# A change to a kernel

A Trainium2 kernel in raw Bass. Each change is traced through the code before it is run; then its result is given, and at the end why.

## The inputs

From the reference program:

~~~python
D_MODEL = 1024
BATCH = 1
SEQ = 512
DEPTH = 2
PLE_DIM = 256
N_EVEN = (DEPTH + 1) // 2
N_ODD = DEPTH // 2
DA_HEADS = 4
DA_HEAD_DIM = 64
DA_V_DIM = 2 * DA_HEAD_DIM
DA_QK_WIDTH = DA_HEADS * 2 * DA_HEAD_DIM
DA_WIDTH = DA_HEADS * DA_V_DIM
HG_HEADS = 4
HG_KDIM = 128
HG_VDIM = 128
HG_KWIDTH = HG_HEADS * HG_KDIM
HG_WIDTH = HG_HEADS * HG_VDIM
HG_CHUNK = 64
DL_HEADS = 16
DL_HEAD_DIM = D_MODEL // DL_HEADS
DL_PAIRS = ((128, 1), (512, 4), (2048, 16))
FFN_DIM = 4 * D_MODEL
ROPE_THETA = 500000.0
ROT_DIM = 64 // 4
ALPHA = (2 * DEPTH) ** 0.25
BETA = (8 * DEPTH) ** -0.25
LN_EPS = 1e-5
Q_BLOCK = 128
DEPTH_2 = 1
GRID_W = 64
N_MEM = 256
EPS = 1e-6
ATT_HEADS = 8
ATT_KV_HEADS = 2
ATT_HEAD_DIM = 64
ATT_WIDTH = ATT_HEADS * ATT_HEAD_DIM
KV_WIDTH = ATT_KV_HEADS * ATT_HEAD_DIM
ROPE_THETA_2 = 10000.0
SGU_GROUPS = 4
SGU_WIDTH = 512
SGU_GROUP_CH = SGU_WIDTH // SGU_GROUPS
SGU_CHUNK = 128
IN_COLS = ATT_WIDTH + 2 * KV_WIDTH + 2 * SGU_WIDTH + 2 * D_MODEL
TOP_K = 2
def setup_inputs(seed=0):
    out = dict(first_inputs(seed))
    for name, value in second_inputs(seed + 1).items():
        if name != "x":
            out[name + "_2"] = value
    return out
def setup_inputs(seed=0):
    import zlib
    import numpy as np
    out = dict(_drawn_inputs(seed))
    spreads = {}
    factors = {'da_lambda': 7.727,
     'da_subln_g': 7.756,
     'hg_lb_logits': 8.0,
     'hg_norm_g': 7.515,
     'ple_norm_g': 3.038,
     'g_q_2': 8.0,
     'g_k_2': 5.934,
     'sgu_ln_b_2': 5.336,
     'g_cross_2': 3.749,
     'g_mem_2': 2.675,
     'b_rg_2': 35.388,
     'b_re_2': 39.403}
    for name, (base, spread) in spreads.items():
        noise = np.random.default_rng([zlib.crc32(name.encode()), seed]).standard_normal(out[name].shape)
        drawn = base * np.exp(spread * noise) if base else spread * noise
        out[name] = __import__('jax').numpy.asarray(drawn.astype(out[name].dtype))
    for name, factor in factors.items():
        out[name] = (out[name] * factor).astype(out[name].dtype)
    return out
~~~

## The kernel

This version passes the check below. Parts that the changes do not touch are left out, as marked.

~~~python
import itertools
import numpy as np
import concourse.bass as bass
from concourse import mybir
from contextlib import ExitStack
F32 = mybir.dt.float32
F32R = mybir.dt.float32r
U32 = mybir.dt.uint32
ACT = mybir.ActivationFunctionType
ALU = mybir.AluOpType
AX = mybir.AxisListType
P = 128
S = 512
NT = S // P
D = 1024
# ... lines 16 to 21 left out
N_EXPERTS = 16
D_EXPERT = 512
HALF = 512
SLOTS = 4
PIECE = 1024
LOOK = 3
# ... lines 28 to 30 left out
C_IDENT = 0
C_CAUSAL = C_IDENT + P
C_DILATED = C_CAUSAL + S
C_PAIR = C_DILATED + S
C_COS1 = C_PAIR + P
C_SIN1 = C_COS1 + NT * 8
# ... lines 37 to 46 stand in the diff
R_PLACE = R_TILE + ALL_TILES
R_TOKEN = R_PLACE + P
R_ALL = R_TOKEN + 2 * NT
def routing_constants():
# ... lines 51 to 58 left out
def shape_constants():
# ... lines 60 to 73 left out
    rows, cols = (np.arange(S) // 64).astype(np.float32), (np.arange(S) % 64).astype(np.float32)
# ... lines 75 to 82 left out
        self.chunk0, self.kc, self.width, self.banks, self.toks = chunk0, kc, width, banks, toks
        self.ready = ready or {}
        self.after = None
# ... lines 86 to 89 left out
class Plan:
    def __init__(self):
        self.groups, self.n_pieces, self.n_banks, self.done, self.freed = [], 0, 0, [], []
        self.before = []
    def place(self, body, trips=1):
        dn, db = sum(len(g.srcs) for g in body), sum(g.banks for g in body)
        first = True
        for _ in range(trips):
            for g in body:
                if first:
                    g.g, g.n, g.b, g.dn, g.db, g.dg = (
                        len(self.groups), self.n_pieces, self.n_banks, dn, db, len(body))
                    g.set0 = 4 * (g.g % 2)
                self.groups.append(g)
                for j in range(len(g.srcs)):
                    last = j == len(g.srcs) - 1
                    used = sum(1 for s, _ in self.done if s == "piece_used")
                    self.done.append(("bank_full", self.n_banks + g.banks) if last else ("piece_used", used + 1))
                self.n_pieces += len(g.srcs)
                self.n_banks += g.banks
            first = False
        return body
    def seal(self):
# ... lines 113 to 116 left out
        last = {}
# ... lines 118 to 122 left out
class Steps:
    def __init__(self, eng, sem):
        self.eng, self.sem, self.n, self.i, self.stride = eng, sem, 0, None, 0
    def mark(self, ins):
        self.n += 1
        ins.then_inc(self.sem, 1)
        return self.n
    def wait(self, n=None):
        self.eng.wait_ge(self.sem, at(self.n if n is None else n, self.stride, self.i))
    def do(self, ins):
        self.mark(ins)
        self.wait()
# ... lines 135 to 139 left out
def bass_two_blocks(nc, t, consts, route_consts, tokens, slot_y, out):
    ctx = ExitStack()
    with ctx:
        def sb(name, shape, dt=F32):
            return ctx.enter_context(nc.sbuf_tensor(name, shape, dt))
        sems = {}
        def sem(name):
            if name not in sems:
                sems[name] = ctx.enter_context(nc.semaphore(name.replace(".", "_")))
            return sems[name]
# ... lines 150 to 152 left out
        xt_h, xt_l = sb("xt_h", [P, 8, S], F32R), sb("xt_l", [P, 8, S], F32R)
        products_only = ExitStack()
        ht_h, ht_l = (products_only.enter_context(nc.sbuf_tensor(n, [P, 8, S], F32R)) for n in ("ht_h", "ht_l"))
        products_only.close()
        spare = sb("spare", [P, 2 * 8 * S])
        XT, HT = (xt_h, xt_l), (ht_h, ht_l)
        X = sb("X", [P, NT, D])
        cst = sb("cst", [P, C_ALL])
        small = sb("small", [P, 768])
        stat = sb("stat", [P, 160])
        def sb_in(stack, name, shape, dt=F32):
            return stack.enter_context(nc.sbuf_tensor(name, shape, dt))
# ... lines 165 to 168 left out
        gated, value_ = sb("gated", [P, HALF]), sb("value", [P, HALF])
        tile_expert = sb("tile_expert", [P, ALL_TILES], mybir.dt.int32)
        token_of = sb("token_of", [P, ALL_TILES], U32)
        slot_of = sb("slot_of", [P, 2, NT], U32)
        hid_h, hid_l = sb("hid_h", [P, 4, P], F32R), sb("hid_l", [P, 4, P], F32R)
        slot_in, slot_out = sb("slot_in", [P, 2, D]), sb("slot_out", [P, 2, D])
# ... lines 175 to 178 left out
        r_tmp = sb_in(routing_only, "r_tmp", [P, 512])
# ... lines 180 to 186 left out
        in_place = sb_in(routing_only, "in_place", [P, 2 * NT, P], F32R)
        routing_only.close()
        back = sb("back", [P, NT, 2, D])
        banks = ctx.enter_context(nc.psum_tensor("bank", [P, 8, HALF], F32))
        bank = [banks[:, b, :] for b in range(8)]
# ... lines 192 to 198 left out
        ident = cst[:, C_IDENT:C_IDENT + P]
# ... lines 200 to 212 left out
        one_lb = small[:, 676:680]
        nlam = small[:, 680:681]
        lam_t = small[:, 682:684]
        eps1, eps2 = small[:, 684:685], small[:, 685:686]
        row_sum = small[:, 712:720].rearrange("p (s c) -> p s c", c=2)
        sums = small[:, 748:764].rearrange("p (s c) -> p s c", c=2)
        inverse = small[:, 732:748].rearrange("p (h s c) -> p h s c", h=2, c=2)
# ... lines 220 to 225 stand in the diff
        rs = stat[:, 96:128]
        ms = stat[:, 128:160]
        plan = Plan()
        def pieces(w, c0, n=HALF, kc=2):
# ... lines 230 to 244 left out
        def ffn_groups(layer, hid0):
# ... lines 246 to 249 left out
            def down(half):
# ... lines 251 to 297 left out
        wd = t["w_down_2"][0].rearrange("e (j p) n -> e j p n", p=P)
        def slot_group(kind, w, banks):
            g = Group(kind, [lambda e, j=j: w[e, j] for j in range(4)], "slot", None, banks=len(banks))
            g.bank = banks
            return g
        def tile_groups():
            return [slot_group("gate", wg, (0,)), slot_group("up", wu, (1,)), slot_group("down", wd, (3, 4))]
        tile_first = plan.place(tile_groups()[:2])
        tile_1, tile_2 = plan.place(tile_groups()), plan.place(tile_groups())
# ... lines 307 to 313 stand in the diff
            name, base = plan.done[n]
            if i is None:
                return sem(name), base
            name1, nxt = plan.done[n + dn]
# ... lines 318 to 329 left out
        def raw_of(n):
            if n < first_expert_piece:
                return w_raw[:, n % SLOTS, :]
            r = (n - first_expert_piece) % RAWS
            if r < SLOTS:
                return w_raw[:, r, :]
            return spare[:, (r - SLOTS) * PIECE:(r - SLOTS + 1) * PIECE]
        def raw_landed(n, dn, i):
            if n < first_expert_piece:
# ... lines 339 to 344 stand in the diff
        HQ, HF, LF = area(0, 4, S), area(2048, 4, S), area(4096, 4, S)
        HI, HG = area(6144, NT, HALF), area(8192, NT, HALF)
        SGF, SGQ = area(10240, 4, S), area(12288, 4, S)
        SGG = spare[:, 6144:8192].rearrange("p (t d) -> p t d", t=NT)
        DMID, DEND, EB, QD, KD, KE = (area(12288 + 512 * k, S) for k in range(6))
        KET, AM, QA, QB = (area(12288 + 512 * k, S) for k in range(6, 10))
# ... lines 351 to 369 left out
        GA, GB = (area(13312, NT, HALF), area(2048, NT, HALF)), area(4096, NT, D)
# ... lines 371 to 466 left out
        def of_tile(step, base, t_, i):
            return at(step * t_ + base, 2 * step, i)
        def moved(name, t_, i):
            return sem(f"{name}{t_ % 2}"), at(16 * (t_ // 2 + 1), 16, i)
        @block.sync
        def _(sp):
            def load(g, i=None):
                for j, piece in enumerate(g.srcs):
                    n = g.n + j
                    if n >= SLOTS:
                        sp.wait_ge(sem("w_lo"), at(n - SLOTS + 1, g.dn, i))
                    dst = w_raw[:, n % SLOTS, :].rearrange("p (c n) -> p c n", c=g.kc)
                    sp.dma_start(dst, piece(i)).then_inc(w_loaded[n % SLOTS], 16)
            sp.dma_start(ident, consts[:, C_IDENT:C_IDENT + P]).then_inc(sem("ident_in"), 16)
            x_v = t["x"][0].rearrange("(t p) d -> t p d", p=P)
            for i in range(NT):
                sp.dma_start(X[:, i, :], x_v[i]).then_inc(sem(f"x_in{i}"), 16)
# ... lines 484 to 500 left out
            for i in range(NT):
                sp.wait_ge(sem("src_ready"), src.start["moe"] + i + 1)
                sp.dma_start(tokens.rearrange("(t p) d -> t p d", p=P)[i], xn[:, i, :]).then_inc(sem("tokens_out"), 16)
            sp.wait_ge(sem("tiles_known"), 1)
            def expert_of(t_, i):
                where = tile_expert[0:1, t_:t_ + 1] if i is None else tile_expert[0:1, bass.ds(2 * i + t_, 1)]
                return sp.value_load(where, min_val=0, max_val=N_EXPERTS - 1)
            def load_pieces(g, expert, i=None):
                for j, piece in enumerate(g.srcs):
                    n = g.n + j
                    src_ap = piece(expert)
                    if n >= first_expert_piece + RAWS:
                        sp.wait_ge(sem("w_lo"), at(n - RAWS + 1, g.dn, i))
                    sp.dma_start(raw_of(n), src_ap).then_inc(raw_landed(n, g.dn, i)[0], 16)
            def load_tile(groups, t_, i=None):
                own_expert, last_expert = expert_of(t_, i), expert_of(t_ - 1, i)
                load_pieces(groups[0], own_expert, i)
                load_pieces(groups[1], own_expert, i)
                load_pieces(groups[2], last_expert, i)
            sp.wait_ge(sem("w_lo"), first_expert_piece)
# ... lines 521 to 536 stand in the diff
            for i in range(NT):
                sp.wait_ge(sem("src_ready"), src.start["final"] + i + 1)
                sp.dma_start(out_v[i], X[:, i, :]).then_inc(sem("stored"), 16)
            sp.wait_ge(sem("stored"), 16 * NT)
        @block.gpsimd
        def _(pool):
            def load(dst, src_ap, name, **kw):
                pool.dma_start(dst, src_ap, **kw).then_inc(sem(name), 16)
# ... lines 545 to 580 left out
            load(rt_raw[:, :, 0:4], t["w_rg_2"][0].rearrange("(c p) g -> p c g", p=P), "router_in")
            load(rt_raw[:, :, 4:20], t["w_re_2"][0].rearrange("(c p) g -> p c g", p=P), "router_in")
            load(moe_gain[:, :], row(t["g_moe_2"][0]), "gain_a")
            load(rc[:, :], route_consts, "route_in")
# ... lines 585 to 598 stand in the diff
                    pool.indirect_dma_start(back[:, i, k, :], None, slot_y,
                                            bass.IndirectOffsetOnAxis(slot_of[:, k, i:i + 1], 0))\
                        .then_inc(sem(f"back{i}"), 16)
        gain_a = {"ln1_0": 32, "ln2_0": 64, "ln1_1": 96, "ln2_1": 128, "m2": 144, "moe": 160}
        @block.scalar
        def _(act):
# ... lines 605 to 607 left out
            def split(n, i, dn):
                if n >= plan.n_pieces:
                    return
                act.wait_ge(*raw_landed(n, dn, i))
                if n >= SLOTS:
                    act.wait_ge(*used(n - SLOTS, i, dn))
                nc.scalar.copy(w_h[:, n % SLOTS, :], raw_of(n)).then_inc(sem("w_hi"), 1)
            def split_for(g, i=None):
                for j in range(len(g.srcs)):
                    if i is not None or g.n + LOOK + j < first_expert_piece or g.n >= first_expert_piece:
                        split(g.n + LOOK + j, i, g.dn)
# ... lines 619 to 631 left out
            def attention(name, steps, probs, pt, ot_dst=None, extra=None):
                s0, n = un.start[name], len(steps)
                per = n // ot_chunks.get(name, 1)
                def exps(k):
# ... lines 636 to 640 left out
                    for c in range(2):
                        p = probs[:, k % 3, c, 0:w.keys]
                        act.wait_ge(sem("at_max"), 2 * (s0 + k) + c + 1)
                        nc.scalar.activation(p, p if w.mask is not None else bank[2 * (k % 2) + c][:, 0:w.keys], ACT.Exp,
                                             scale=1.0 if w.mask is None else -1.0, bias=neg_max[:, k % 4, c:c + 1],
# ... lines 646 to 653 left out
                def out_chunk(hp):
                    act.wait_ge(sem("ot_done"), hp + 1)
                    nc.scalar.copy(ot_dst[0][:, hp, :], bank[O_BANK][:, :]).then_inc(sem("ot_hi"), 1)
# ... lines 657 to 665 left out
            def pairs(name, steps, probs, pt, work):
                s0, n, h0, o0 = un.start[name], len(steps), pair_start[name], ot.start[name]
                def exps(k):
# ... lines 669 to 673 left out
                    for c in range(2):
                        p = probs[:, k % 3, c, 0:w.keys]
                        act.wait_ge(sem("at_max"), 2 * (s0 + k) + c + 1)
                        nc.scalar.activation(p, p if w.mask is not None else bank[2 * (k % 2) + c][:, 0:w.keys], ACT.Exp,
                                             scale=1.0 if w.mask is None else -1.0, bias=neg_max[:, k % 4, c:c + 1],
# ... lines 679 to 729 left out
                    act.wait_ge(sem("bank_full"), g.b + i + 1)
# ... lines 731 to 764 left out
                        act.wait_ge(sem("bank_full"), at(g.b + m + 1, g.db, i))
# ... lines 766 to 782 left out
                    act.wait_ge(sem("bank_full"), g.b + i + 1)
# ... lines 784 to 835 left out
                act.wait_ge(sem("bank_full"), m0_hf.b + h + 1)
# ... lines 837 to 839 left out
                act.wait_ge(sem("bank_full"), m0_hq.b + h + 1)
# ... lines 841 to 853 left out
                    act.wait_ge(sem("bank_full"), g.b + i + 1)
# ... lines 855 to 859 left out
                act.wait_ge(sem("bank_full"), m0_hg.b + i + 1)
# ... lines 861 to 878 left out
            for k, g in enumerate(seq):
                split_rest(g) if k == 0 else split_for(g)
                if 1 <= k <= 4:
                    dst = l_qt if k <= 2 else l_kt
# ... lines 883 to 898 left out
                    act.wait_ge(sem("bank_full"), g.b + i + 1)
                    nc.scalar.activation(dst[:, i, :], bank[g.set0 + i][:, :], ACT.Gelu_apprx_tanh)\
                        .then_inc(sem("freed_by_act"), 1)
            def gate(k):
                g = m2_gates[k]
                dst = GA[k] if k < 2 else GB[:, :, (k - 2) * HALF:(k - 1) * HALF]
                for i in range(NT):
                    act.wait_ge(sem("bank_full"), g.b + i + 1)
# ... lines 907 to 947 left out
            def cross_square(i):
                square_tile("cross", X[:, i, :], i, (sem("bank_free"), plan.freed[m2_out[1].g][1] - 3 + i))
# ... lines 950 to 966 left out
            def take(g, dst, scale, n):
                for m in range(4):
                    act.wait_ge(sem("bank_full"), g.b + m + 1)
# ... lines 970 to 982 left out
            for i in range(NT):
                square_tile("moe", X[:, i, :], i, (sem("bank_free"), plan.freed[c_o[1].g][1] - 3 + i), moe_junk[:, :])
                if i >= 2:
                    router_tile(i - 2)
            router_tile(2)
            router_tile(3)
            act.wait_ge(sem("rt.g"), 1)
# ... lines 990 to 1001 stand in the diff
                nc.scalar.copy(xs_h[:, t_ % 2, 4 * half:4 * half + 4, :],
                               bank[5 + half][:, :].rearrange("p (c s) -> p c s", c=4)).then_inc(sem("m_xhi"), 1)
            def output(t_, half, g, i=None):
                act.wait_ge(sem("bank_full"), at(g.b + half + 1, g.db, i))
                if half == 0 and t_ >= 2:
                    act.wait_ge(*moved("y_stored", t_ - 2, i))
                nc.scalar.copy(slot_out[:, t_ % 2, half * HALF:(half + 1) * HALF], bank[3 + half][:, :])\
                    .then_inc(sem("m_out"), 1)
            def store(t_, i=None):
# ... lines 1011 to 1029 stand in the diff
                for half in range(2):
                    output(t_, half, down, i)
                store(t_, i)
            for half in range(2):
                slots_hi(0, half)
            expert_tile(tile_first, 0)
            expert_tile(tile_1, 1)
            expert_tile(tile_2, 2)
# ... lines 1038 to 1047 stand in the diff
                    own.wait()
                own.do(nc.scalar.activation(w_raw[:, 0, :], X[:, i, :], ACT.Square, accum_out=ms[:, i:i + 1]))
                nc.scalar.activation(sd[:, i:i + 1], ms[:, i:i + 1], ACT.Sqrt, bias=eps2, scale=1.0 / D)\
                    .then_inc(sem("final_root"), 1)
        @block.vector
        def _(dve):
            own = Steps(dve, sem("dve_step"))
            V = nc.vector
            def tell(sem_, n=1):
                own.wait()
                dve.sem_inc(sem_, n)
            def split(n, i, dn):
                if n >= plan.n_pieces:
                    return
                dve.wait_ge(sem("w_hi"), at(n + 1, dn, i))
                s_ = n % SLOTS
                V.tensor_tensor(w_l[:, s_, :], raw_of(n), w_h[:, s_, :].bitcast(F32), ALU.subtract)\
                    .then_inc(sem("w_lo"), 1)
            def split_for(g, i=None):
                for j in range(len(g.srcs)):
                    if i is not None or g.n + LOOK + j < first_expert_piece or g.n >= first_expert_piece:
                        split(g.n + LOOK + j, i, g.dn)
# ... lines 1070 to 1072 left out
            def full(g, k, i=None):
                dve.wait_ge(sem("bank_full"), at(g.b + k + 1, g.db, i))
                return bank[g.set0 + k]
            def transposed(name, dst, toks=S):
                for c in range(tr_chunks.get(name, 8)):
                    k = c0_of.get(name, 0) + c
                    dve.wait_ge(sem("tr_hi"), tr.start[name] + c + 1)
                    V.tensor_tensor(dst[1][:, k, 0:toks], tr_bank(name, c)[:, 0:toks], dst[0][:, k, 0:toks].bitcast(F32),
                                    ALU.subtract).then_inc(sem("tr_lo"), 1)
            def evacuate(g, dst, cols=slice(0, HALF)):
                for i in range(g.banks):
                    V.tensor_copy(dst[:, i, cols], full(g, i)[:, 0:g.width]).then_inc(sem("bank_free"), 1)
# ... lines 1085 to 1087 left out
            def layer_norm_stats(name, src_v, halves, done=0):
                for a in range(done, halves):
                    half_stats(src_v, a)
                own.wait()
                for i in range(NT):
                    own.mark(V.bn_aggr(mv[:, i, :], bn[:, i, 0:halves, :].rearrange("p a s -> p (a s)")))
                own.wait()
# ... lines 1095 to 1109 left out
            def lo_tile(name, i):
                for half in range(2):
                    dve.wait_ge(sem("tr_hi"), tr.start[name] + 2 * i + half + 1)
                    chunks = slice(4 * half, 4 * half + 4)
                    V.tensor_tensor(xt_l[:, chunks, toks_of(i)], tile_bank(name, i, half).rearrange("p (c s) -> p c s", c=4),
                                    xt_h[:, chunks, toks_of(i)].bitcast(F32), ALU.subtract).then_inc(sem("tr_lo"), 1)
# ... lines 1116 to 1235 left out
            def tail(layer, groups):
                outp, ffn, proj, gate = groups
                ln1, ln2 = f"ln1_{layer}", f"ln2_{layer}"
                def residual(k, i):
                    g, cols = outp[k], slice(k * HALF, (k + 1) * HALF)
# ... lines 1241 to 1303 left out
                last = gate[0].g - 1
# ... lines 1305 to 1325 left out
                def gated_e(k, i):
                    g, cols = gate[k], slice(k * HALF, (k + 1) * HALF)
# ... lines 1328 to 1383 left out
            for a in range(2):
                own.do(V.tensor_tensor_reduce(out=area(12288, 64), in0=lam_in[:, 2 * a, :], in1=lam_in[:, 2 * a + 1, :],
                                              scale=1.0, scalar=0.0, op0=ALU.mult, op1=ALU.add,
# ... lines 1387 to 1489 left out
            def hgrn_norm(k):
# ... lines 1491 to 1493 left out
                if 2 <= k < 6:
                    i = k - 2
                    for h in range(4):
                        hv = slice(h * P, (h + 1) * P)
                        ins = V.scalar_tensor_tensor(HI[:, i, hv], HI[:, i, hv], rs[:, 4 * i + h:4 * i + h + 1],
# ... lines 1499 to 1510 left out
            for i in range(NT):
                for h in range(4):
                    hv, col = slice(h * P, (h + 1) * P), 16 + 4 * i + h
                    ins = V.scalar_tensor_tensor(d_o[:, i, hv], d_o[:, i, hv], rs[:, col:col + 1], sub_g, ALU.mult, ALU.mult)
# ... lines 1515 to 1572 left out
            for i in range(NT):
                dve.wait_ge(sem("sgu_mm"), i + 1)
                dve.wait_ge(sem("freed_by_act"), plan.freed[m2_su.g][1] - 3 + i)
                for g in range(4):
                    cols = slice(g * P, (g + 1) * P)
                    ins = V.scalar_tensor_tensor(SU[:, i, cols], bank[SIDE + i][:, cols], b_s[:, g:g + 1], SU[:, i, cols],
# ... lines 1579 to 1624 left out
            def add_to_x(g, k, i):
                cols = slice(k * HALF, (k + 1) * HALF)
# ... lines 1627 to 1680 left out
            def rt(start, *shape):
                v = r_tmp[:, start:start + int(np.prod(shape))]
                return v.rearrange("p (t g) -> p t g", g=shape[1]) if len(shape) == 2 else v
# ... lines 1684 to 1689 left out
            def best(v, m, shifted, key, one_hot, signal=None):
                own.do(V.tensor_reduce(m, v, AX.X, ALU.max))
                ins = V.tensor_tensor(shifted, v, m.unsqueeze(2).to_broadcast(wide), ALU.subtract)
# ... lines 1693 to 1715 left out
            own.wait()
# ... lines 1717 to 1720 left out
            V.tensor_tensor(rt(32, NT), rt(152, NT), rt(148, NT), ALU.subtract).then_inc(sem("rt.e"), 1)
            dve.wait_ge(sem("rt.exp"), 2)
# ... lines 1723 to 1750 left out
            own.wait()
            slot_f, tile_f, place_f = rt(428, 2 * NT), rt(436, 2 * NT), rt(444, 2 * NT)
# ... lines 1753 to 1758 left out
            own.do(V.tensor_tensor(begun[:, :, :], tile_f.unsqueeze(2).to_broadcast(by_tile),
                                   tile_no.unsqueeze(1).to_broadcast(by_tile), ALU.is_equal))
            own.do(V.tensor_tensor(in_tile[:, :, :], begun[:, :, :],
                                   rc[:, R_TOKEN:R_TOKEN + 2 * NT].unsqueeze(2).to_broadcast(by_tile), ALU.mult))
            for k in range(2):
                js = slice(NT * k, NT * k + NT)
# ... lines 1765 to 1781 stand in the diff
                dve.wait_ge(sem("m_xhi"), of_tile(2, half + 1, t_, i))
                V.tensor_tensor(xs_l[:, t_ % 2, chunks, :], bank[5 + half][:, :].rearrange("p (c s) -> p c s", c=4),
                                xs_h[:, t_ % 2, chunks, :].bitcast(F32), ALU.subtract).then_inc(sem("m_xlo"), 1)
            def expert_tile(groups, t_, i=None, more=True):
                gate, up, *down = groups
# ... lines 1787 to 1802 stand in the diff
            expert_tile(tile_1, 1)
            expert_tile(tile_2, 2)
# ... lines 1805 to 1829 stand in the diff
            T = nc.tensor
            def product(g, i=None, js=None, tiles=False, then=None):
                set0 = g.set0
                hi_op, lo_op = g.lhs
                last_piece = len(g.srcs) - 1
                js, ms_ = js or range(len(g.srcs)), range(g.banks)
                for m, j in [(m, j) for m in ms_ for j in js] if tiles else [(m, j) for j in js for m in ms_]:
                    n = g.n + j
                    if j == 0 and plan.before[g.g] is not None:
                        if (tiles or g.banked) and i is None:
                            name, free = freed(g, i)
                            pe.wait_ge(sem(name), free - (plan.groups[plan.before[g.g]].banks - 1 - m))
# ... lines 1842 to 1846 left out
                    wh = w_h[:, n % SLOTS, :].rearrange("p (c n) -> p c n", c=g.kc)
                    wl = w_l[:, n % SLOTS, :].rearrange("p (c n) -> p c n", c=g.kc)
# ... lines 1849 to 1859 left out
                    for kk in range(g.kc):
# ... lines 1861 to 1864 left out
                        for p, (a, b) in enumerate(((hi_op, wh), (hi_op, wl), (lo_op, wh))):
                            first, last = j == kk == p == 0, j == last_piece and kk == g.kc - 1 and p == 2
# ... lines 1867 to 1872 left out
                    if j == last_piece:
                        mm.then_inc(sem("bank_full"), 1)
# ... lines 1875 to 2170 left out
            T.matmul(bank[7][:, 0:64], ones[:, :], summed[:, 0:NT, :].rearrange(flat), start=True, stop=False)
            T.matmul(bank[7][:, 0:64], rc[:, R_BEFORE:R_BEFORE + P], choice[:, 2, :, :].rearrange(flat),
                     start=False, stop=True).then_inc(sem("ranked"), 1)
            for j in range(2 * NT):
                if j % NT == 0:
                    pe.wait_ge(sem("placed"), j // NT + 1)
# ... lines 2177 to 2183 stand in the diff
                for half in range(2):
                    if t_:
                        pe.wait_ge(sem("m_xlo"), of_tile(2, half - 1, t_, i))
                    for c in range(4):
                        pair = slot_in[:, t_ % 2, (2 * half + c // 2) * 2 * P:(2 * half + c // 2 + 1) * 2 * P]
                        mm = T.transpose(bank[5 + half][:, toks_of(c)],
                                         pair.rearrange("p (f c) -> p c f", c=2)[:, c % 2, :], ident)
                    mm.then_inc(sem("m_xtrans"), 1)
            def hidden_transposed(t_, i=None):
                pe.wait_ge(sem("m_val"), of_tile(1, 1, t_, i))
                for c in range(4):
                    mm = T.transpose(bank[2][:, toks_of(c)], value_[:, toks_of(c)], ident)
                mm.then_inc(sem("m_trans"), 1)
            def slot_product(g, operand, i, js=None):
                for j in js or range(4):
                    n = g.n + j
                    pe.wait_ge(sem("w_lo"), at(n + 1, g.dn, i))
                    wh, wl = (w[:, n % SLOTS, :].rearrange("p (c n) -> p c n", c=2) for w in (w_h, w_l))
# ... lines 2202 to 2206 left out
                    mm.then_inc(sem("bank_full" if j == 3 else "piece_used"), 1)
            xs_h, xs_l = (v[:, :, :].rearrange("p c s -> p (c s)").rearrange("p (r c s) -> p r c s", r=4, c=8)
                          for v in XT)
            def expert_tile(groups, t_, i=None, more=True):
                gate, up, *down = groups
                def tokens(c):
                    return xs_h[:, t_ % 2, c, :], xs_l[:, t_ % 2, c, :]
                pe.wait_ge(sem("m_xlo"), of_tile(2, 2, t_, i))
# ... lines 2215 to 2239 stand in the diff
                            mm.then_inc(sem("bank_full"), 1)
# ... lines 2241 to 2256 stand in the diff
        "w_s_2", "b_s_2", "w_sgu_out_2", "w_out_2", "g_cross_2", "g_mem_2", "w_cq_2", "w_ckv_2", "w_co_2",
        "g_moe_2", "w_rg_2", "b_rg_2", "w_re_2", "b_re_2", "w_gate_2", "w_up_2", "w_down_2", "g_final_2"]
def kernel(**inputs):
    import numpy as _np
# ... lines 2261 to 2282 left out
~~~

## The check

Each version is built for the chip and then run in the instruction-level simulator with its race detector on. The run must end, and the outputs must be finite and agree with the reference within bounds. A version can fail by a data race, a semaphore race, a deadlock, NaN or inf, wrong values, a read of memory that it has not written, or a refusal by the build. The simulator fills memory that was never written with NaN and refuses most reads of bytes that still belong to an earlier tile.

## Change 1, to the kernel above

~~~diff
--- before.py
+++ after.py
@@ -37,10 +37,11 @@
 C_COS2 = C_SIN1 + NT * 8
 C_SIN2 = C_COS2 + NT * 32
 C_ALL = C_SIN2 + NT * 32
-SLOT_TILES = 2 * S // P + N_EXPERTS - 1
+TILES = 2 * S // P + N_EXPERTS - 1
+SLOT_TILES = TILES - 2
 ALL_TILES = 24
 LOOP_TILE = 3
-PAIRS = (SLOT_TILES - LOOP_TILE - 2) // 2
+PAIRS = (TILES - LOOP_TILE - 2) // 2
 R_BEFORE = 0
 R_START = R_BEFORE + P
 R_TILE = R_START + ALL_TILES
@@ -220,6 +221,7 @@
         neg_max = small[:, 720:728].rearrange("p (s c) -> p s c", c=2)
         inv_sum = small[:, 728:732].rearrange("p (s c) -> p s c", c=2)
         share = small[:, 704:704 + 2 * NT].rearrange("p (k t) -> p k t", k=2)
+        late_share = small[:, 764:766]
         bn = stat[:, 0:48].rearrange("p (t a s) -> p t a s", t=NT, a=2)
         mv = stat[:, 48:56].rearrange("p (t a) -> p t a", t=NT)
         sd = stat[:, 64:96]
@@ -307,7 +309,7 @@
         tile_pair = [tile_groups(), tile_groups()]
         plan.place([*tile_pair[0], *tile_pair[1]], PAIRS)
         tile_21, tile_22 = plan.place(tile_groups()), plan.place(tile_groups())
-        down_last = plan.place(tile_groups()[2:])
+        down_last = plan.place([slot_group("down", wd, (5, 6))])
         first_expert_piece = tile_first[0].n
         plan.seal()
         def used(n, i, dn, trips=2):
@@ -339,6 +341,15 @@
                 return w_loaded[n % SLOTS], at(16 * (n // SLOTS + 1), 16 * dn // SLOTS, i)
             m = n - first_expert_piece
             return e_loaded[m % RAWS], at(16 * (m // RAWS + 1), 16 * dn // RAWS, i)
+        LATE = (TILES - 2, TILES - 1)
+        quarters_h, quarters_l = (v[:, :, :].rearrange("p c s -> p (c s)").rearrange("p (r n) -> p r n", r=4) for v in XT)
+        PICK = quarters_h[:, 2, :].rearrange("p (i l s) -> p i l s", i=NT, l=2)
+        HID_LAST = [quarters_h[:, 3, HALF * k:HALF * (k + 1)].rearrange("p (c s) -> p c s", c=4) for k in range(2)]
+        DIAG = xt_l[:, 4:8, :].rearrange("p c s -> p (c s)").rearrange("p (j s) -> p j s", s=P)
+        Y_LATE = [(quarters_l[:, 2, :], quarters_l[:, 3, :]),
+                  (quarters_h[:, 1, :], quarters_l[:, 1, :])]
+        Y_BANK = (3, 5)
+        SUM_BANK = (0, 3, 5, 0)
         block = ctx.enter_context(nc.Block())
         GAIN = [area(14336 + D * k, D) for k in range(3)]
         JUNK = area(12288, D)
@@ -521,16 +532,16 @@
             sp.wait_ge(sem("bank_full"), c_v.b + c_v.banks)
             expert = expert_of(0, None)
             load_pieces(tile_first[0], expert)
-            sp.wait_ge(*moved("slot_in", 0, None))
+            sp.wait_ge(sem("tokens_known"), 1)
             load_pieces(tile_first[1], expert)
             load_tile(tile_1, 1)
             load_tile(tile_2, 2)
             with sp.Fori(0, PAIRS) as i:
                 for k in range(2):
                     load_tile(tile_pair[k], LOOP_TILE + k, i)
-            load_tile(tile_21, SLOT_TILES - 2)
-            load_tile(tile_22, SLOT_TILES - 1)
-            expert = expert_of(SLOT_TILES - 1, None)
+            load_tile(tile_21, TILES - 2)
+            load_tile(tile_22, TILES - 1)
+            expert = expert_of(TILES - 1, None)
             for g in down_last:
                 load_pieces(g, expert)
             out_v = out[0].rearrange("(t p) d -> t p d", p=P)
@@ -585,14 +596,14 @@
             load(FINAL_GAIN, row(t["g_final_2"]), "gain_b")
             pool.wait_ge(sem("tokens_out"), 16 * NT)
             pool.wait_ge(sem("tokens_known"), 1)
-            for t_ in range(SLOT_TILES):
+            for t_ in range(TILES):
                 if t_ >= 2:
                     pool.wait_ge(sem("m_xtrans"), 2 * (t_ - 1))
                 pool.indirect_dma_start(slot_in[:, t_ % 2, :], None, tokens,
                                         bass.IndirectOffsetOnAxis(token_of[:, t_:t_ + 1], 0))\
                     .then_inc(moved("slot_in", t_, None)[0], 16)
             pool.wait_ge(sem("slots_known"), 1)
-            for last in (SLOT_TILES - 2, SLOT_TILES - 1):
+            for last in (LATE[0] - 2, LATE[0] - 1):
                 pool.wait_ge(*moved("y_stored", last, None))
             for i in range(NT):
                 for k in range(2):
@@ -990,12 +1001,15 @@
             nc.scalar.activation(r_tmp[:, 16:32], r_tmp[:, 0:16], ACT.Exp).then_inc(sem("rt.exp"), 1)
             act.wait_ge(sem("rt.e"), 1)
             nc.scalar.activation(r_tmp[:, 36:40], r_tmp[:, 32:36], ACT.Exp).then_inc(sem("rt.exp"), 1)
+            own.do(nc.scalar.activation(gated[:, 0:1], eps1, ACT.Silu))
             for j in range(LOOK):
                 split(first_expert_piece + j, None, 0)
+            act.wait_ge(sem("late_product"), 1)
+            nc.scalar.copy(late_share, bank[7][:, 256:258]).then_inc(sem("late_copy"), 1)
             xs_h = xt_h[:, :, :].rearrange("p c s -> p (c s)").rearrange("p (r c s) -> p r c s", r=4, c=8)
-            def hidden_hi(t_, i=None):
+            def hidden_hi(t_, i=None, dst=hid_h):
                 act.wait_ge(sem("m_trans"), of_tile(1, 1, t_, i))
-                nc.scalar.copy(hid_h[:, :, :].rearrange("p c s -> p (c s)"), bank[2][:, :])\
+                nc.scalar.copy(dst[:, :, :].rearrange("p c s -> p (c s)"), bank[2][:, :])\
                     .then_inc(sem("m_hi"), 1)
             def slots_hi(t_, half, i=None):
                 act.wait_ge(sem("m_xtrans"), of_tile(2, half + 1, t_, i))
@@ -1011,19 +1025,31 @@
                 act.wait_ge(sem("m_out"), of_tile(2, 2, t_, i))
                 dst = slots_y[t_] if i is None else slots_y[bass.ds(2 * i + t_, 1)].rearrange("o p d -> (o p) d")
                 act.dma_start(dst, slot_out[:, t_ % 2, :]).then_inc(moved("y_stored", t_, i)[0], 16)
+            def late_hi(k, g):
+                for half in range(2):
+                    act.wait_ge(sem("bank_full"), g.b + half + 1)
+                    nc.scalar.activation(Y_LATE[k][0][:, half * HALF:(half + 1) * HALF], bank[Y_BANK[k] + half][:, :],
+                                         ACT.Copy, scale=late_share[:, k:k + 1]).then_inc(sem("late_copy"), 1)
             def expert_tile(groups, t_, i=None, more=True):
                 gate, up, *down = groups
                 for j in range(4):
                     if j == 2 and t_:
                         hidden_hi(t_ - 1, i)
+                    if j == 2 and t_ == 0:
+                        slots_hi(1, 0)
+                        slots_hi(1, 1)
                     split(gate.n + LOOK + j, i, gate.dn)
+                if i is None and t_ == 0:
+                    act.wait_ge(sem("late_product"), 2)
+                    nc.scalar.copy(PICK.rearrange("p i l s -> p (i l s)"),
+                                   banks[:, 3:5, :].rearrange("p b n -> p (b n)")).then_inc(sem("late_copy"), 1)
                 act.wait_ge(sem("bank_full"), at(gate.b + 1, gate.db, i))
                 nc.scalar.activation(gated[:, :], bank[0][:, :], ACT.Silu).then_inc(sem("m_silu"), 1)
                 for j in range(4):
-                    if j >= 2 and more:
+                    if j >= 2 and more and t_:
                         slots_hi(t_ + 1, j - 2, i)
                     split(up.n + LOOK + j, i, up.dn)
-                if down:
+                if down and more:
                     down_tile(down[0], t_ - 1, i)
             def down_tile(down, t_, i=None):
                 split_for(down, i)
@@ -1038,10 +1064,16 @@
             with act.Fori(0, PAIRS) as i:
                 for k in range(2):
                     expert_tile(tile_pair[k], LOOP_TILE + k, i)
-            expert_tile(tile_21, SLOT_TILES - 2)
-            expert_tile(tile_22, SLOT_TILES - 1, more=False)
-            hidden_hi(SLOT_TILES - 1)
-            down_tile(down_last[0], SLOT_TILES - 1)
+            expert_tile(tile_21, TILES - 2)
+            expert_tile(tile_22, TILES - 1, more=False)
+            for j in range(4):
+                split(tile_22[2].n + LOOK + j, None, 0)
+                if j == 2:
+                    hidden_hi(TILES - 1, dst=HID_LAST[0])
+            split(down_last[0].n + LOOK, None, 0)
+            late_hi(0, tile_22[2])
+            own.do(nc.scalar.activation(ms[:, 8:9], eps1, ACT.Sqrt))
+            late_hi(1, down_last[0])
             for i in range(NT):
                 act.wait_ge(sem("final_x"), i + 1)
                 if i:
@@ -1765,17 +1797,27 @@
                 V.tensor_tensor(in_place[:, js, :], place_f[:, js].unsqueeze(2).to_broadcast([P, NT, P]),
                                 rc[:, R_PLACE:R_PLACE + P].unsqueeze(1).to_broadcast([P, NT, P]), ALU.is_equal)\
                     .then_inc(sem("placed"), 1)
-            V.tensor_copy(slot_of[:, :, :].rearrange("p k t -> p (k t)"), slot_f).then_inc(sem("slots_known"), 1)
             dve.wait_ge(sem("numbered"), 1)
             V.tensor_copy(token_of[:, :], bank[7][:, 128:128 + ALL_TILES]).then_inc(sem("tokens_known"), 1)
-            for j in range(LOOK):
+            late, shares, early = rt(452, 2 * NT, 2), rt(492, 2 * NT, 2), rt(468, 2 * NT)
+            flat_share = share.rearrange("p k t -> p (k t)")
+            for k in range(2):
+                own.mark(V.tensor_scalar(late[:, :, k], tile_f, float(LATE[k]), None, ALU.is_equal))
+            own.wait()
+            V.tensor_tensor(shares, late, flat_share.unsqueeze(2).to_broadcast([P, 2 * NT, 2]), ALU.mult)\
+                .then_inc(sem("late_value"), 1)
+            split(first_expert_piece, None, 0)
+            V.tensor_tensor(DIAG, ident.unsqueeze(1).to_broadcast([P, 4 * NT, P]),
+                            rt(452, 4 * NT).unsqueeze(2).to_broadcast([P, 4 * NT, P]), ALU.mult)\
+                .then_inc(sem("late_value"), 1)
+            for j in range(1, LOOK):
                 split(first_expert_piece + j, None, 0)
             xs_h, xs_l = (v[:, :, :].rearrange("p c s -> p (c s)").rearrange("p (r c s) -> p r c s", r=4, c=8)
                           for v in XT)
-            def hidden_lo(t_, i=None):
+            def hidden_lo(t_, i=None, hid=(hid_h, hid_l)):
                 dve.wait_ge(sem("m_hi"), of_tile(1, 1, t_, i))
-                V.tensor_tensor(hid_l[:, :, :].rearrange("p c s -> p (c s)"), bank[2][:, :],
-                                hid_h[:, :, :].rearrange("p c s -> p (c s)").bitcast(F32), ALU.subtract)\
+                V.tensor_tensor(hid[1][:, :, :].rearrange("p c s -> p (c s)"), bank[2][:, :],
+                                hid[0][:, :, :].rearrange("p c s -> p (c s)").bitcast(F32), ALU.subtract)\
                     .then_inc(sem("m_lo"), 1)
             def slots_lo(t_, half, i=None):
                 chunks = slice(4 * half, 4 * half + 4)
@@ -1787,16 +1829,34 @@
                 for j in range(4):
                     if j == 2 and t_:
                         hidden_lo(t_ - 1, i)
+                    if j == 2 and t_ == 0:
+                        slots_lo(1, 0)
+                        slots_lo(1, 1)
                     split(gate.n + LOOK + j, i, gate.dn)
                 for j in range(4):
-                    if j >= 2 and more:
+                    if j >= 2 and more and t_:
                         slots_lo(t_ + 1, j - 2, i)
                     split(up.n + LOOK + j, i, up.dn)
+                if i is None and t_ == 0:
+                    dve.wait_ge(sem("late_value"), 1)
+                    own.do(V.tensor_tensor(early, late[:, :, 0], late[:, :, 1], ALU.add))
+                    own.do(V.tensor_scalar(early, early, -1.0, 1.0, ALU.mult, ALU.add))
+                    own.mark(V.tensor_tensor(flat_share, flat_share, early, ALU.mult))
+                    own.do(V.tensor_tensor(slot_f, slot_f, early, ALU.mult))
+                    V.tensor_copy(slot_of[:, :, :].rearrange("p k t -> p (k t)"), slot_f).then_inc(sem("slots_known"), 1)
                 dve.wait_ge(sem("bank_full"), at(up.b + 1, up.db, i))
                 dve.wait_ge(sem("m_silu"), of_tile(1, 1, t_, i))
                 V.tensor_tensor(value_[:, :], bank[1][:, :], gated[:, :], ALU.mult).then_inc(sem("m_val"), 1)
-                for g in down:
-                    split_for(g, i)
+                if more:
+                    for g in down:
+                        split_for(g, i)
+            def late_lo(k):
+                for half in range(2):
+                    dve.wait_ge(sem("late_copy"), 2 * k + half + 3)
+                    cols = slice(half * HALF, (half + 1) * HALF)
+                    V.scalar_tensor_tensor(Y_LATE[k][1][:, cols], bank[Y_BANK[k] + half][:, :], late_share[:, k:k + 1],
+                                           Y_LATE[k][0][:, cols].bitcast(F32), ALU.mult, ALU.subtract)\
+                        .then_inc(sem("late_value"), 1)
             for half in range(2):
                 slots_lo(0, half)
             expert_tile(tile_first, 0)
@@ -1805,25 +1865,45 @@
             with dve.Fori(0, PAIRS) as i:
                 for k in range(2):
                     expert_tile(tile_pair[k], LOOP_TILE + k, i)
-            expert_tile(tile_21, SLOT_TILES - 2)
-            expert_tile(tile_22, SLOT_TILES - 1, more=False)
-            hidden_lo(SLOT_TILES - 1)
-            for g in down_last:
-                split_for(g)
+            expert_tile(tile_21, TILES - 2)
+            expert_tile(tile_22, TILES - 1, more=False)
+            for j in range(4):
+                split(tile_22[2].n + LOOK + j, None, 0)
+                if j == 2:
+                    hidden_lo(TILES - 1, hid=HID_LAST)
+            split(down_last[0].n + LOOK, None, 0)
             dve.wait_ge(sem("gain_b"), 32)
+            dve.wait_ge(sem("late_copy"), 1)
+            def gathered(i):
+                dve.wait_ge(sem(f"back{i}"), 32)
+                own.do(V.scalar_tensor_tensor(X[:, i, :], back[:, i, 0, :], share[:, 0, i:i + 1], X[:, i, :],
+                                              ALU.mult, ALU.add))
+                own.mark(V.scalar_tensor_tensor(X[:, i, :], back[:, i, 1, :], share[:, 1, i:i + 1], X[:, i, :],
+                                                ALU.mult, ALU.add))
+            def picked_up(i):
+                own.wait()
+                dve.wait_ge(sem("late_product"), i + 3)
+                V.tensor_tensor(X[:, i, :], X[:, i, :],
+                                banks[:, SUM_BANK[i]:SUM_BANK[i] + 2, :].rearrange("p b n -> p (b n)"), ALU.add)\
+                    .then_inc(sem("final_x"), 1)
             def normalised(i):
                 dve.wait_ge(sem("final_root"), i + 1)
                 own.do(V.reciprocal(rs[:, i:i + 1], sd[:, i:i + 1]))
                 V.scalar_tensor_tensor(X[:, i, :], X[:, i, :], rs[:, i:i + 1], FINAL_GAIN, ALU.mult, ALU.mult)\
                     .then_inc(sem("src_ready"), 1)
-            for i in range(NT):
-                dve.wait_ge(sem(f"back{i}"), 32)
-                own.do(V.scalar_tensor_tensor(X[:, i, :], back[:, i, 0, :], share[:, 0, i:i + 1], X[:, i, :],
-                                              ALU.mult, ALU.add))
-                V.scalar_tensor_tensor(X[:, i, :], back[:, i, 1, :], share[:, 1, i:i + 1], X[:, i, :],
-                                       ALU.mult, ALU.add).then_inc(sem("final_x"), 1)
-                if i:
-                    normalised(i - 1)
+            late_lo(0)
+            gathered(0)
+            late_lo(1)
+            gathered(1)
+            picked_up(0)
+            gathered(2)
+            picked_up(1)
+            normalised(0)
+            gathered(3)
+            picked_up(2)
+            normalised(1)
+            picked_up(3)
+            normalised(2)
             normalised(NT - 1)
         @block.tensor
         def _(pe):
@@ -2177,7 +2257,13 @@
                 mm = T.matmul(bank[7][:, 128:128 + ALL_TILES], in_place[:, j, :], in_tile[:, j, :],
                               start=j == 0, stop=j == 2 * NT - 1)
             mm.then_inc(sem("numbered"), 1)
-            for _ in range(4):
+            pe.wait_ge(sem("late_value"), 1)
+            pe.wait_ge(sem("tokens_known"), 1)
+            for j in range(2 * NT):
+                mm = T.matmul(bank[7][:, 256:258], in_place[:, j, :].bitcast(F32), r_tmp[:, 492 + 2 * j:494 + 2 * j],
+                              start=j == 0, stop=j == 2 * NT - 1)
+            mm.then_inc(sem("late_product"), 1)
+            for _ in range(2):
                 T.matmul(bank[4][:, :], ident, X[:, 0, 0:HALF], start=True, stop=True)
             def slots_transposed(t_, i=None):
                 pe.wait_ge(*moved("slot_in", t_, i))
@@ -2215,25 +2301,30 @@
                 if t_:
                     pe.wait_ge(sem("m_silu"), of_tile(1, 0, t_, i))
                 slot_product(gate, tokens, i, (0, 1))
+                if t_ == 0:
+                    slots_transposed(1)
                 if t_:
                     hidden_transposed(t_ - 1, i)
                 slot_product(gate, tokens, i, (2, 3))
                 slot_product(up, tokens, i, (0, 1))
-                if more:
+                if more and t_:
                     slots_transposed(t_ + 1, i)
                 slot_product(up, tokens, i, (2, 3))
-                if down:
+                if down and more:
                     down_product(down[0], t_ - 1, i)
-            def down_product(g, t_, i=None):
-                pe.wait_ge(sem("m_lo"), of_tile(1, 1, t_, i))
-                if t_:
-                    pe.wait_ge(sem("m_out"), of_tile(2, 0, t_, i))
-                for j in range(4):
+            def down_product(g, t_, i=None, js=range(4), hid=(hid_h, hid_l)):
+                if js[0] == 0:
+                    pe.wait_ge(sem("m_lo"), of_tile(1, 1, t_, i))
+                    if t_ == 0:
+                        pe.wait_ge(sem("late_copy"), 2)
+                    if t_ and g.bank[0] == 3:
+                        pe.wait_ge(sem("m_out"), of_tile(2, 0, t_, i))
+                for j in js:
                     n = g.n + j
                     pe.wait_ge(sem("w_lo"), at(n + 1, g.dn, i))
                     for half in range(2):
                         wh, wl = (w[:, n % SLOTS, half * HALF:(half + 1) * HALF] for w in (w_h, w_l))
-                        for p, (a, b) in enumerate(((hid_h, wh), (hid_h, wl), (hid_l, wh))):
+                        for p, (a, b) in enumerate(((hid[0], wh), (hid[0], wl), (hid[1], wh))):
                             mm = T.matmul(bank[g.bank[half]][:, :], a[:, j, :], b, start=j == p == 0,
                                           stop=j == 3 and p == 2)
                         if j == 3:
@@ -2241,16 +2332,43 @@
                     if j < 3:
                         mm.then_inc(sem("piece_used"), 1)
             slots_transposed(0)
+            pe.wait_ge(sem("late_value"), 2)
+            for i in range(NT):
+                for k in range(2):
+                    j = k * NT + i
+                    mm = T.matmul(bank[3 + i // 2][:, 2 * P * (i % 2):2 * P * (i % 2) + 2 * P], in_place[:, j, :],
+                                  DIAG[:, 2 * j:2 * j + 2, :].rearrange("p l s -> p (l s)"), start=k == 0, stop=k == 1)
+            mm.then_inc(sem("late_product"), 1)
             expert_tile(tile_first, 0)
             expert_tile(tile_1, 1)
             expert_tile(tile_2, 2)
             with pe.Fori(0, PAIRS) as i:
                 for k in range(2):
                     expert_tile(tile_pair[k], LOOP_TILE + k, i)
-            expert_tile(tile_21, SLOT_TILES - 2)
-            expert_tile(tile_22, SLOT_TILES - 1, more=False)
-            hidden_transposed(SLOT_TILES - 1)
-            down_product(down_last[0], SLOT_TILES - 1)
+            expert_tile(tile_21, TILES - 2)
+            expert_tile(tile_22, TILES - 1, more=False)
+            down_product(tile_22[2], LATE[0], js=(0, 1))
+            hidden_transposed(LATE[1])
+            down_product(tile_22[2], LATE[0], js=(2, 3))
+            down_product(down_last[0], LATE[1], hid=HID_LAST)
+            def late_sums(i, k):
+                b = SUM_BANK[i]
+                if i == 3:
+                    pe.wait_ge(sem("final_x"), 1)
+                pe.wait_ge(sem("late_value"), 2 * k + 4)
+                for half in range(2):
+                    for p in range(2):
+                        mm = T.matmul(bank[b + half][:, :], PICK[:, i, k, :], Y_LATE[k][p][:, half * HALF:(half + 1) * HALF],
+                                      start=k == p == 0, stop=k == p == 1)
+                if k:
+                    mm.then_inc(sem("late_product"), 1)
+            late_sums(0, 0)
+            late_sums(1, 0)
+            late_sums(0, 1)
+            late_sums(1, 1)
+            for i in (2, 3):
+                late_sums(i, 0)
+                late_sums(i, 1)
 _INS = ["x", "p", "ev_w_in", "ev_w_out", "da_lambda", "da_subln_g", "hg_lb_logits", "hg_norm_g", "od_w_in",
         "od_w_out", "ln1_g", "ln1_b", "ffn_w1", "ffn_w2", "ln2_g", "ln2_b", "ple_w_proj", "ple_w_gate",
         "ple_norm_g", "mem_2", "g_mix_2", "w_in_2", "g_q_2", "g_k_2", "w_att_out_2", "sgu_ln_g_2", "sgu_ln_b_2",
~~~

### Trace

1. The diff in order:
   - Constants: `TILES = 23`, `SLOT_TILES = 21`, `PAIRS = 9`.
   - `late_share` is `small[:, 764:766]`. `down_last` moves to banks 5, 6.
   - `PICK`, `HID_LAST`, `DIAG` and `Y_LATE` are views of `xt_h`/`xt_l`.
   - Sync: the wait before `tile_first[1]` changes from `slot_in` to `tokens_known`.
   - Pool: 23 gathers; the back gather waits on `y_stored` of tiles 19 and 20.
   - Scalar: table warm-ups, `late_copy`, tile 1's slots moved earlier, `late_hi`.
   - Vector: `late`, `shares`, `DIAG`, `early`, a later `slots_known`, `late_lo`, a new tail.
   - Tensor: a bank 7 product, PICK in banks 3, 4, a split down product, `late_sums`.

2. Tile ranges. The loop covers t = 3..20 (9 pairs), then 21 and 22. `if down and more` stores t-1 in each call up to tile 21's, so tiles 0..20 are stored. The largest row block is 20, inside 21 blocks. Even tiles 0..20 take one semaphore to 16*11 = 176; odd tiles 1..19 take the other to 160. Pool's waits for 20 and 19 are exactly those. Each output of t waits for the store of t-2, so all 21 stores precede the back gather.

3. Scratch. `slot_f` is 428..435, `tile_f` 436..443, `place_f` 444..451, `late` 452..467, `early` 468..475, `shares` 492..507, inside 512. `sums` ends at 763 and `small` has 768 columns, so `late_share` fits. Any earlier user of 452..507 is in left-out lines. Both `late` writes are marked and `own.wait()` precedes their readers.

4. Quarters are 1024 wide. Slot tokens use quarters 0 and 1 of h and l. PICK takes h2 (4*2*128 = 1024), HID_LAST h3 (two 512s), DIAG l2 and l3 (16*128 = 2048). Earlier PE reads of XT precede `numbered`, for which the vector engine waits before DIAG. Y_LATE[0] reuses l2/l3 after DIAG's product, ordered by the first late `bank_full`. Y_LATE[1] uses h1/l1, last read by tile 21, before `down_last` fills its banks. These close.

5. Bank 7. Can the new product overwrite token numbers while they are read? `pe.wait_ge(sem("tokens_known"), 1)` stands before it and the `token_of` copy posts that count. Its start clears bits, not bytes, as the Trainium skill states on PSUM. Both operands are fp32 (`bitcast(F32)` against `r_tmp`). `late_value` 1 covers `shares`.

6. PICK. `in_place[:, j, :]` as stationary and diagonal `late` as moving give [slot, l, token]. For i = 0..3 the outputs are bank 3 columns 0 and 256, then bank 4 columns 0 and 256. Each pair k = 0, 1 completes before the next start in that bank, so the cleared bits harm nothing. Scalar copies at `late_product` 2 and posts `late_copy` 2; tile 0's down product waits for 2 before writing banks 3, 4.

7. Start-up cycle? Scalar splits three pieces, then waits `late_product` 1. Vector posts `late_value` 1 before its first split and DIAG after it; that split needs only `w_hi`. PE then has both values. In tile 0, scalar splits n+3 and n+4 (needs piece n used), then waits `m_xtrans` 3, 4. PE does gate pieces 0, 1, then transposes tile 1 after `m_xlo` 1 and 2, which `slots_lo(0, .)` posts. No cycle.

8. `slots_known` now comes in tile 0. `early` zeroes share and slot for the choices that `late` marks, so they fetch row 0 with share 0; row 0 belongs to stored tile 0 and is finite. `shares` read the share before it was overwritten, and `late_value` 1 is awaited. The back gather overlays routing buffers; the last reader of `in_place` is PICK's product, and `y_stored` of tile 20 follows it.

9. End of tile 22. Down pieces 0, 1 wait `m_lo` 22 and `m_out` 42; outputs 0..20 post 42. `hidden_transposed(22)` follows with bank 2 already read. Splits go to `tile_22[2].n` + 3..6, then `down_last.n` + 3: all pieces exactly once. Split n+5 needs n+1 used, done before the transpose; n+6 needs n+2, done after it, which does not wait for scalar's later `hidden_hi`. `down_last` waits `m_lo` 23, posted by HID_LAST's lo. Banks 5, 6 were last read before `m_xlo` 46, which tile 22 awaited.

10. Late counts. `late_copy`: share 1, PICK 2, hi 3..6; `late_lo(k)` waits 2k+half+3, giving 3, 4, 5, 6. `late_value`: 1, 2, then 3, 4 and 5, 6; sums wait 4 and 6. `late_product`: 1, 2, then 3..6 in token order; `picked_up(i)` waits i+3. Sum banks are 0/1, 3/4, 5/6, 0/1. Banks 3, 4 are free at `late_value` 4; banks 5, 6 are written after 6 was awaited in `late_sums(0, 1)`. The reuse of 0/1 waits `final_x` 1, posted by `picked_up(0)`. That needs only `late_product` 3, so no cycle. Scalar's read of `late_share` is ordered by PE's `late_copy` 2 wait through `bank_full`.

11. Vector tail. `own.wait()` in `picked_up` covers the marked X write; scalar's square waits `final_x`; `normalised(i)` waits the root. `w_raw[:, 0, :]` as scratch follows all splits through `final_x`.

12. Sync's weaker wait. Pieces 4..7 of the experts go to `spare[:, 0:4096]`. The old `slot_in` wait implied that `tokens_out` had finished reading `xn`; `tokens_known` does not. Is `xn` in `spare`? Its definition is left out. Other engine readers of spare before routing precede `tokens_known` in the vector engine's chain. No printed line shows an overlap, so the point stays open as a risk rather than a finding.

13. Values: late rows carry the scaled hi plus lo parts and a 0/1 pick, keeping precision. Operands are legal: one PSUM input per vector instruction, F32R on both sides of the pick product. The counts close in every printed place. The riskiest new access is the load into `spare` after only `tokens_known`; the next is the reuse of banks 0/1, closed by `pe.wait_ge(sem("final_x"), 1)`. The forecast is a pass, with a data race on `xn` as the main alternative.

Verdict before the run: it passes the check (chance of passing: 69 in 100).

### Result

The version passed the check.

## Why change 1 passed

A near version deadlocked:

~~~text
DeadlockException: Deadlock detected!
simulate(): machine quiescent with 49 timeline(s) still parked — deadlock:
  core 0 I-1227: parked on SemWait { wait: SyncWait { sync_type: semaphore, id: 122, ant_name: Some("src_ready"), wait_mode: sem_ge_imm, wait_value: Some(51), wait_reg: None }, receive_overhead_ns: 0 }
  core 0 I-16042: parked on SemWait { wait: SyncWait { sync_type: semaphore, id: 121, ant_name: Some("w_lo"), wait_mode: sem_ge_imm, wait_value: Some(554), wait_reg: None }, receive_overhead_ns: 29 }
~~~

From that version to this one (the hunks that bear on the fault; 5 others are left out):

~~~diff
--- before.py
+++ after.py
@@ -1064,10 +1065,11 @@
                 for k in range(2):
                     expert_tile(tile_pair[k], LOOP_TILE + k, i)
-            expert_tile(tile_21, SLOT_TILES - 2)
-            expert_tile(tile_22, SLOT_TILES - 1, more=False)
+            expert_tile(tile_21, TILES - 2)
+            expert_tile(tile_22, TILES - 1, more=False)
             for j in range(4):
                 split(tile_22[2].n + LOOK + j, None, 0)
                 if j == 2:
-                    hidden_hi(SLOT_TILES - 1, dst=HID_LAST[0])
+                    hidden_hi(TILES - 1, dst=HID_LAST[0])
+            split(down_last[0].n + LOOK, None, 0)
             late_hi(0, tile_22[2])
             own.do(nc.scalar.activation(ms[:, 8:9], eps1, ACT.Sqrt))
@@ -1864,10 +1866,11 @@
                 for k in range(2):
                     expert_tile(tile_pair[k], LOOP_TILE + k, i)
-            expert_tile(tile_21, SLOT_TILES - 2)
-            expert_tile(tile_22, SLOT_TILES - 1, more=False)
+            expert_tile(tile_21, TILES - 2)
+            expert_tile(tile_22, TILES - 1, more=False)
             for j in range(4):
                 split(tile_22[2].n + LOOK + j, None, 0)
                 if j == 2:
-                    hidden_lo(SLOT_TILES - 1, hid=HID_LAST)
+                    hidden_lo(TILES - 1, hid=HID_LAST)
+            split(down_last[0].n + LOOK, None, 0)
             dve.wait_ge(sem("gain_b"), 32)
             dve.wait_ge(sem("late_copy"), 1)
~~~

The easiest place to break was the tail, where `down_last` is no longer fed by `split_for`. Its four pieces follow `tile_22[2]`. The loop `split(tile_22[2].n + LOOK + j, None, 0)` with `LOOK = 3` and j = 0..3 covers tile 22's last down piece and `down_last` pieces 0, 1 and 2. Piece 3 is split only by `split(down_last[0].n + LOOK, None, 0)`, which stands on both the scalar and the vector engine.

The near version lacks that line on both. For piece 3 neither `w_hi` nor `w_lo` rises, while `down_product` still issues `pe.wait_ge(sem("w_lo"), at(n + 1, g.dn, i))`. The message shows a wait for `w_lo` 554. That is likely this wait, 554 then being the full piece count (a total that no printed line states). `src_ready` 51 is likely the sync engine's store wait, starved further down.

The other differing lines shown rename `SLOT_TILES` to `TILES`. The near version's constants are not printed, so that its tile counts come out the same is inferred; the missing split is enough for the hang by itself.

The deciding rule comes from the code: every count waited for needs increments that add up to it. The message, with a wait for `w_lo` that is never met, agrees with the missing one.

The trace in hindsight. The forecast was right. Step 9 decided it: splits at `tile_22[2].n` + 3..6, then `down_last.n` + 3, each piece once, which is exactly what the near version lacks. Its counts recompute: `m_lo` 22 and 23, `m_out` 42, `m_xlo` 46.

One false statement is in step 10: `picked_up(0)` "needs only `late_product` 3". It also follows `late_lo(0)`, `late_lo(1)`, `gathered(0)` and `gathered(1)` on the vector engine, so it needs `late_copy` 3 to 6 and `back0` and `back1` at 32. None of these waits for the reuse of banks 0/1, so no cycle arises and the conclusion stands.

Step 12 rested on left-out lines about `xn` and `spare`. The pass shows that the detector found no race there; the chip was not run. Step 3 also left earlier users of the scratch open.

To carry over. When a look-ahead loop of weight splits is unrolled by hand at the tail, list the piece numbers that each engine splits and match them to the last `w_lo` count the consumer waits for.
